# A change to a kernel

A Trainium2 kernel in Tile for eight cores. Each change is traced through the code before it is run; then its result is given, and at the end why.

## The inputs

From the reference program:

~~~python
D_MODEL = 1024
BATCH = 1
SEQ = 1024
DEPTH = 1
N_META = 16
CHUNK = 128
HGRN_HEADS = 4
HGRN_HEAD_DIM = 128
HGRN_WIDTH = HGRN_HEADS * HGRN_HEAD_DIM
CONV_GROUPS = 4
CONV_WIDTH_CH = 512
CONV_K = 3
MIX_WIDTH = HGRN_WIDTH + CONV_WIDTH_CH
IN_PROJ_WIDTH = 4 * HGRN_WIDTH + 3 * CONV_WIDTH_CH
N_EXPERTS = 64
TOP_K = 8
EXPERT_FF = 256
SHARED_FF = 256
ROUTED_SCALE = 2.5
EXPERT_BLOCK = 128
EPS = 1e-6
kernel_name = 'hymba_hgrn2_shortconv_moe'
_drawn_inputs = setup_float32
def setup_float32(seed: int = 0) -> dict:
    key = jax.random.key(0)
    ks = jax.random.split(key, 20)
    nrm = jax.random.normal
    return {
        'x': nrm(ks[0], (BATCH, SEQ, D_MODEL), jnp.float32),
        'meta_tokens': nrm(ks[1], (N_META, D_MODEL), jnp.float32),
        'norm_mix_g': 1.0 + 0.02 * nrm(ks[2], (DEPTH, D_MODEL), jnp.float32),
        'w_in': nrm(ks[3], (DEPTH, D_MODEL, IN_PROJ_WIDTH), jnp.float32) * D_MODEL ** -0.5,
        'lb_table': 0.5 * nrm(ks[4], (DEPTH + 1, HGRN_WIDTH), jnp.float32),
        'hgrn_norm_g': 1.0 + 0.02 * nrm(ks[5], (DEPTH, HGRN_WIDTH), jnp.float32),
        'conv_w': nrm(ks[6], (DEPTH, CONV_K, CONV_WIDTH_CH), jnp.float32) * CONV_K ** -0.5,
        'conv_norm_g': 1.0 + 0.02 * nrm(ks[7], (DEPTH, CONV_WIDTH_CH), jnp.float32),
        'w_out': nrm(ks[8], (DEPTH, MIX_WIDTH, D_MODEL), jnp.float32) * MIX_WIDTH ** -0.5,
        'norm_ffn_g': 1.0 + 0.02 * nrm(ks[9], (DEPTH, D_MODEL), jnp.float32),
        'w_router': nrm(ks[10], (DEPTH, D_MODEL, N_EXPERTS), jnp.float32) * D_MODEL ** -0.5,
        'router_bias': 0.01 * nrm(ks[11], (DEPTH, N_EXPERTS), jnp.float32),
        'w_gate_e': nrm(ks[12], (DEPTH, N_EXPERTS, D_MODEL, EXPERT_FF), jnp.float32) * D_MODEL ** -0.5,
        'w_up_e': nrm(ks[13], (DEPTH, N_EXPERTS, D_MODEL, EXPERT_FF), jnp.float32) * D_MODEL ** -0.5,
        'w_down_e': nrm(ks[14], (DEPTH, N_EXPERTS, EXPERT_FF, D_MODEL), jnp.float32) * EXPERT_FF ** -0.5,
        'w_gate_s': nrm(ks[15], (DEPTH, D_MODEL, SHARED_FF), jnp.float32) * D_MODEL ** -0.5,
        'w_up_s': nrm(ks[16], (DEPTH, D_MODEL, SHARED_FF), jnp.float32) * D_MODEL ** -0.5,
        'w_down_s': nrm(ks[17], (DEPTH, SHARED_FF, D_MODEL), jnp.float32) * SHARED_FF ** -0.5,
        'norm_final_g': 1.0 + 0.02 * nrm(ks[18], (D_MODEL,), jnp.float32),
    }
def setup_float32(seed=0):
    import zlib
    import numpy as np
    out = dict(_drawn_inputs(seed))
    spreads = {}
    factors = {}
    for name, (base, spread) in spreads.items():
        noise = np.random.default_rng([zlib.crc32(name.encode()), seed]).standard_normal(out[name].shape)
        drawn = base * np.exp(spread * noise) if base else spread * noise
        out[name] = __import__('jax').numpy.asarray(drawn.astype(out[name].dtype))
    for name, factor in factors.items():
        out[name] = (out[name] * factor).astype(out[name].dtype)
    return out
def setup_inputs():
    return {k: jnp.asarray(v).astype(jnp.bfloat16) for k, v in setup_float32(0).items()}
~~~

## The kernel

This version passes the check below. Parts that the changes do not touch are left out, as marked.

~~~python
import numpy as np
import concourse.bass as bass
from concourse import mybir
from concourse.kernels.custom_comms.mesh import (
    tile_mesh_allgather_device,
    tile_mesh_alltoall_device,
    tile_mesh_reducescatter_device,
)
F32 = mybir.dt.float32
F16 = mybir.dt.float16
BF16 = mybir.dt.bfloat16
U8 = mybir.dt.uint8
# ... lines 13 to 17 left out
PSUM = bass.MemoryType.PSUM
GROUPS = [list(range(8))]
# ... lines 20 to 22 left out
H = 16
NT = 512
T = H + NT
TOK = 1024
CAP = 192
NCH = CAP // 16
# ... lines 29 to 71 left out
def kernel(tc, ins, outs):
# ... lines 73 to 79 left out
    mask_d = nc.inline_tensor(m16, name="c_m16")
# ... lines 81 to 97 left out
    def after(ins, *deps):
        for d in deps:
            tc.add_manual_dep(
                ins.ins,
                d.ins.name,
                mybir.DependencyInfo(mybir.DependencyClass.Sync, mybir.DependencyReason.DATA),
                reason="pacing",
            )
        return ins
    with ExitStack() as st:
        P = st.enter_context(tc.tile_pool(name="const", bufs=1))
        W = st.enter_context(tc.tile_pool(name="wts", bufs=1))
        MX = ExitStack()
        M = MX.enter_context(tc.tile_pool(name="mix", bufs=1))
        MS = MX.enter_context(tc.tile_pool(name="mixs", bufs=2))
        xt = []
        for i in range(4):
            t = M.tile([128, 1024], BF16, name=f"xt{i}")
            nc.sync.dma_start(out=t[:], in_=x[bass.ds(s_half * 512 + i * 128, 128), :])
            xt.append(t)
        ident = P.tile([128, 128], F16, name="ident")
        nc.scalar.dma_start(out=ident[:], in_=ident_d[:, :])
        xh_m = M.tile([16, 1024], BF16, name="xh_m")
        xh_x = M.tile([16, 1024], BF16, name="xh_x")
        nc.scalar.dma_start(out=xh_m[:], in_=ins["meta_tokens"][:, :])
        nc.scalar.dma_start(out=xh_x[:], in_=x[496:512, :])
        halfm = P.tile([128, 1], F32, name="halfm")
        nc.sync.dma_start(out=halfm[:], in_=half_d[bass.ds(sp, 1)].rearrange("o p c -> (o p) c"))
# ... lines 126 to 135 stand in the diff
            nc.sync.dma_start(
                out=win[:, :, g, :],
# ... lines 138 to 144 stand in the diff
        nc.sync.dma_start(out=wout[:], in_=ins["w_out"][0].rearrange("(k p) n -> p k n", p=128))
        wr = W.tile([128, 8, 64], BF16, name="wr")
        nc.sync.dma_start(out=wr[:], in_=ins["w_router"][0].rearrange("(k p) n -> p k n", p=128))
        gffn = P.tile([128, 1024], BF16, name="gffn")
        nc.sync.dma_start(out=gffn[:], in_=ins["norm_ffn_g"][0:1, :].to_broadcast([128, 1024]))
        rbias = P.tile([128, 64], BF16, name="rbias")
        nc.sync.dma_start(out=rbias[:], in_=ins["router_bias"][0:1, :].to_broadcast([128, 64]))
        k16 = P.tile([128, c16.shape[1]], F16, name="k16")
        nc.sync.dma_start(out=k16[:], in_=c16_d[:, :])
# ... lines 154 to 168 stand in the diff
            b = pool.tile([128, 8, 256], BF16, name=f"wue{e}")
            c = pool.tile([128, 2, 1024], BF16, name=f"wde{e}")
            for t, n in ((a, "w_gate_e"), (b, "w_up_e"), (c, "w_down_e")):
                d = nc.sync.dma_start(out=t[:], in_=ins[n][0, e].rearrange("(k p) n -> p k n", p=128))
                after(d, *deps)
            wge.append(a)
            wue.append(b)
            wde.append(c)
# ... lines 177 to 182 left out
        one1 = P.tile([128, 1], F32, name="one1")
        nc.gpsimd.memset(one1[:], 1.0)
        epst = P.tile([128, 1], F32, name="epst")
        nc.gpsimd.memset(epst[:], EPS)
        z16 = P.tile([128, 512], F16, name="z16")
        nc.gpsimd.memset(z16[:], 0.0)
        h1 = P.tile([128, 1024], F32, name="h1")
        xT2 = P.tile([128, 8, 128], F16, name="xT2")
        xrow = P.tile([128, 1024], F16, name="xrow")
        gates = P.tile([128, 64], F16, name="gates")
        vT = P.tile([128, 32], F32, name="vT")
        def rstd_of(ss, n, dst):
            nc.scalar.activation(dst, ss, ACT.Ln, scale=1.0 / n, bias=epst[0 : dst.shape[0], :])
# ... lines 196 to 213 stand in the diff
                nc.vector.tensor_scalar_add(lb[:, 0:1], lb[:, 0:1], 1.0)
                nc.vector.reciprocal(lb[:, 0:1], lb[:, 0:1])
                nc.vector.tensor_scalar(lb[:, 1:2], lb[:, 0:1], -1.0, 1.0, op0=ALU.mult, op1=ALU.add)
# ... lines 217 to 249 stand in the diff
                        for k in range(8):
                            nc.tensor.matmul(
                                p_[:, j, 0 : a1 - a0],
                                lhsT=win[:, k, g, :],
                                rhs=xT[:, k, a0:a1],
                                start=(k == 0),
                                stop=(k == 7),
                            )
                    return p_
                def halves(t, p_, fn):
                    for j, (a0, a1) in enumerate(SPL):
                        fn(t[:, a0:a1], p_[:, j, 0 : a1 - a0])
                ez = M.tile([128, T], F32, name="ez")
                halves(ez, proj(1), lambda o, i_: nc.scalar.activation(o, i_, ACT.Exp, scale=-1.0))
                nc.scalar.activation(ez[:], ez[:], ACT.Ln, bias=one1[:])
                nc.scalar.activation(ez[:], ez[:], ACT.Exp, scale=-1.0)
                lf = M.tile([128, T], F32, name="lf")
                nc.scalar.activation(lf[:], ez[:], ACT.Ln, scale=omlb, bias=lbf)
                kk = M.tile([128, T], F32, name="kk")
                nc.vector.tensor_scalar(kk[:], ez[:], nomlb, omlb, op0=ALU.mult, op1=ALU.add)
                nc.vector.tensor_scalar_mul(kk[:, 0:H], kk[:, 0:H], hm1[:])
                b = M.tile([128, T], F32, name="b")
                nc.vector.tensor_tensor_scan(
                    b[:], one1[:, 0:1].to_broadcast([128, T]), lf[:], 0.0, op0=ALU.mult, op1=ALU.add
                )
                bx = b[:, H:T]
                kx = kk[:, H:T]
                b0 = b[:, H - 1 : H + 384 : 128]
                bend = b[:, H + 127 : T : 128]
                q = M.tile([128, T], F32, name="q")
                halves(q, proj(0), lambda o, i_: nc.scalar.copy(o, i_))
                qx = q[:, H:T]
                pvt = ps.tile([128, 4, 128], F32, name="b5")
                for i in range(4):
                    for k in range(8):
                        nc.tensor.matmul(
                            pvt[:, i, :],
                            lhsT=xT[:, k, H + i * 128 : H + (i + 1) * 128],
                            rhs=win[:, k, 2, :],
# ... lines 289 to 303 stand in the diff
                    bend.unsqueeze(2).to_broadcast([128, 4, 128]),
                    bx.rearrange("p (c t) -> p c t", c=4),
                    op=ALU.subtract,
                )
                nc.vector.tensor_tensor(
# ... lines 309 to 326 stand in the diff
                pdS = ps.tile([128, 4, 128], F32, name="b5")
                pdh = ps.tile([128, 128], F32, name="b7")
# ... lines 329 to 334 stand in the diff
                for c in range(4):
                    nc.vector.scalar_tensor_tensor(
                        S16[:] if c == 3 else S[:, c + 1, :],
                        S[:, c, :],
                        dcc[:, 0, c : c + 1],
                        pdS[:, c, :],
                        op0=ALU.mult,
                        op1=ALU.add,
# ... lines 343 to 371 stand in the diff
                            pA[s0 : s0 + L, c, s0 + L : s0 + 2 * L],
                            lhsT=kt_[:, n, :],
                            rhs=qt_[:, n, :],
# ... lines 375 to 389 stand in the diff
                    )
# ... lines 391 to 448 stand in the diff
                )
                Sall = M.tile([128, 4, 128], F16, name="Sall")
                for c in range(4):
# ... lines 452 to 477 stand in the diff
                sq = M.tile([128, 1024], BF16, name="sq2")
                for j in range(2):
                    for a in (1, 0):
                        for h in range(4):
# ... lines 482 to 488 left out
                for j in range(2):
                    js = slice(j * 512, (j + 1) * 512)
                    nc.vector.tensor_tensor(h1[:, js], po[:, j, :], xown[:, js], op=ALU.add)
                    nc.scalar.activation(sq[:, js], h1[:, js], ACT.Square, accum_out=ss2[:, j : j + 1])
                ss = MS.tile([128, 1], F32, name="ssx")
                nc.vector.tensor_add(ss[:], ss2[:, 0:1], ss2[:, 1:2])
                rs = MS.tile([128, 1], F32, name="rsx")
                rstd_of(ss[:], 1024, rs[:])
                pt = psD.tile([128, 8, 128], F16, name="pt")
                for j in range(2):
                    js = slice(j * 512, (j + 1) * 512)
                    nc.vector.scalar_tensor_tensor(
                        xrow[:, js], h1[:, js], rs[:], gffn[:, js], op0=ALU.mult, op1=ALU.mult
                    )
                    for k in range(j * 4, j * 4 + 4):
                        nc.tensor.transpose(pt[:, k, :], xrow[:, k * 128 : (k + 1) * 128], ident[:])
                    nc.vector.tensor_copy(xT2[:, j * 4 : j * 4 + 4, :], pt[:, j * 4 : j * 4 + 4, :])
                tile_mesh_allgather_device(
                    tc, rows_d[:, :], xrow[:], "R p f -> S (R p) f", replica_groups=GROUPS
# ... lines 508 to 512 left out
                nc.scalar.activation(sc[:], pl[:], ACT.Exp, scale=-1.0)
# ... lines 514 to 528 left out
                nc.vector.tensor_scalar(gates[:], mk[:], gsum[:], 2.5, op0=ALU.mult, op1=ALU.mult)
        with tc.tile_pool(name="moe", bufs=1) as Q, tc.tile_pool(name="moes", bufs=2) as QS:
            gR = Q.tile([128, 8, 8], F16, name="gR")
            tile_mesh_alltoall_device(
                tc, gR[:], gates[:].rearrange("p (s e) -> p s e", s=8), replica_groups=GROUPS
            )
            tc.keep_in_program_order(nc.scalar.preload_act_table_set("silu_and_others"))
            rowi = Q.tile([128, 2, 8], U32, name="rowi")
            rowg = Q.tile([128, 2, 8], U32, name="rowg")
            RW = Q.tile([128, 2, 2, 8], F32, name="RW")
            with tc.tile_pool(name="psI", bufs=1, space=PSUM) as psI:
                ps = psI.tile([128, 4, 128], F32, name="pgu0")
                for j in range(4):
                    w = wgs if j < 2 else wus
                    for k in range(8):
                        nc.tensor.matmul(
                            ps[:, j, :],
# ... lines 546 to 550 left out
                sl = Q.tile([128, 2, 128], F32, name="sl")
                nc.scalar.activation(sl[:], ps[:, 0:2, :], ACT.Silu)
                hs = Q.tile([128, 2, 128], BF16, name="hs")
                nc.vector.tensor_tensor(hs[:], sl[:], ps[:, 2:4, :], op=ALU.mult)
                pd = psI.tile([128, 2, 512], F32, name="pds")
                for j in range(2):
                    for f in range(2):
                        nc.tensor.matmul(
                            pd[:, j, :],
                            lhsT=hs[:, f, :],
                            rhs=wds[:, f, j * 512 : (j + 1) * 512],
                            start=(f == 0),
                            stop=(f == 1),
                        )
# ... lines 565 to 572 stand in the diff
                    after(
                        nc.scalar.dma_start(
                            out=part_d[lo:hi, :].rearrange("(r p) c -> p r c", p=128),
                            in_=zt[:].unsqueeze(1).to_broadcast([128, 4, 1024]),
                        ),
                        g_ms,
                    )
                after(nc.scalar.dma_start(out=part_d[TOK : TOK + 128, :], in_=zt[:]), g_ms)
                after(nc.scalar.dma_start(out=part_d[TOK + 128 : TOK + CAP, :], in_=zt[0 : CAP - 128, :]), g_ms)
                pp = psI.tile([128, 8, 8], F32, name="pp")
                nc.tensor.matmul(pp[:], lhsT=C16("tri"), rhs=Ms[:], start=True, stop=False)
                for tt in range(7):
                    nc.tensor.matmul(
                        pp[:, tt + 1 : 8, :],
                        lhsT=C16("ones"),
                        rhs=Ms[:, tt : tt + 1, :].to_broadcast([128, 7 - tt, 8]),
# ... lines 589 to 591 left out
                pos = Q.tile([128, 64], I32, name="pos")
                nc.vector.scalar_tensor_tensor(
# ... lines 594 to 597 left out
                    op0=ALU.mult,
                    op1=ALU.add,
                )
                jp = Q.tile([128, 64], I32, name="jp")
                nc.vector.tensor_scalar(jp[:], pos[:], 15, None, op0=ALU.bitwise_and)
                jc = Q.tile([128, 64], I32, name="jc")
                nc.vector.tensor_scalar(jc[:], pos[:], 4, None, op0=ALU.arith_shift_right)
                A = Q.tile([128, 64, 16], F16, name="A")
# ... lines 606 to 620 left out
                nc.vector.tensor_tensor(
                    B[:, :, 0, :, :],
                    B0v,
                    C16("tok8").unsqueeze(2).unsqueeze(3).to_broadcast([128, 8, 8, NCH]),
                    op=ALU.mult,
                )
                nc.vector.tensor_tensor(
                    B[:, :, 1, :, :], B0v, gR[:].unsqueeze(3).to_broadcast([128, 8, 8, NCH]), op=ALU.mult
                )
                pD = psI.tile([128, 2, 8, NCH], F32, name="pDi")
                for tt in range(8):
                    nc.tensor.matmul(
                        pD[:],
# ... lines 634 to 638 left out
                Dm = Q.tile([128, 2, 8, NCH], F16, name="Dm")
                nc.vector.tensor_tensor(
                    Dm[:],
                    pD[:],
                    C16("emask").unsqueeze(1).unsqueeze(3).to_broadcast([128, 2, 8, NCH]),
                    op=ALU.mult,
# ... lines 645 to 647 left out
                LM = Q.tile([128, 2, 8, NCH], F32, name="LM")
                nc.vector.tensor_tensor(
                    LM[:],
                    pL[:],
                    C32("cmask").unsqueeze(1).unsqueeze(2).to_broadcast([128, 2, 8, NCH]),
                    op=ALU.mult,
                )
                for b_, (c0, c1) in enumerate(((0, 8), (8, NCH))):
# ... lines 656 to 662 stand in the diff
                    RW[:, 0],
                    0.0,
                    C32("dump").unsqueeze(2).to_broadcast([128, 2, 8]),
                    op0=ALU.is_equal,
                    op1=ALU.mult,
                )
                nc.vector.tensor_tensor(rowi[:], t3[:], t2[:], op=ALU.add)
            with tc.tile_pool(name="psE", bufs=1, space=PSUM) as psE:
# ... lines 671 to 674 left out
                xrt = [
                    [Q.tile([128, 1024], F16, name=f"xr{b_}_{i}") for b_ in range(2)] for i in range(3)
                ]
                hbuf = [Q.tile([128, 2, 256], BF16, name=f"h_{i}") for i in range(2)]
                for i in range(2):
                    nc.gpsimd.memset(hbuf[i][:, :, CAP:256], 0.0)
                def gather(e):
                    xr[e] = []
                    for b_, (r0, n) in enumerate(BLK):
                        g = xrt[e % 3][b_]
                        nc.gpsimd.indirect_dma_start(
# ... lines 686 to 688 left out
                            in_offset=bass.IndirectOffsetOnAxis(ap=rowg[:, b_, e : e + 1], axis=0),
# ... lines 690 to 692 left out
                def transp(e):
                    g = QS.tile([128, 8, CAP], F16, name="xg")
                    for h in range(2):
                        pt = psE.tile([128, 4, 2, 128], F16, name=f"pt{h}")
                        for k in range(4):
                            kk_ = h * 4 + k
                            for b_, (r0, n) in enumerate(BLK):
                                nc.tensor.transpose(
                                    pt[:, k, b_, :],
                                    xr[e][b_][:, kk_ * 128 : (kk_ + 1) * 128],
                                    ident[:],
                                )
                        src = pt[:].rearrange("p k b j -> p k (b j)")[:, :, 0:CAP]
                        if h == 0:
                            nc.vector.tensor_copy(g[:, 0:4, :], src)
                        else:
                            nc.scalar.copy(g[:, 4:8, :], src)
                    xg[e] = g
                def gate_up(e):
                    pg = psE.tile([128, 2, CAP], F32, name="pg")
                    pu = psE.tile([128, 2, CAP], F32, name="pu")
                    for w, p_ in ((wge[e], pg), (wue[e], pu)):
# ... lines 715 to 719 left out
                                    rhs=xg[e][:, k, :],
                                    start=(k == 0),
                                    stop=(k == 7),
                                )
# ... lines 724 to 730 stand in the diff
                        pd = psF.tile([128, 2, 512], F32, name=f"pd{b_}")
                        for j in range(2):
                            for f in range(2):
                                nc.tensor.matmul(
# ... lines 735 to 744 left out
                        else:
                            nc.scalar.mul(ye[0:n, :], pd[0:n].rearrange("p a b -> p (a b)"), g_)
                        sc_ = nc.gpsimd.indirect_dma_start(
# ... lines 748 to 751 left out
                            compute_op=ALU.add,
                        )
                        if b_ == 1:
                            tc.declare_no_dep(sc_.ins, first.ins, reason="the two row blocks of an expert are disjoint")
                        else:
# ... lines 757 to 762 stand in the diff
                for e in range(8):
                    if e + 1 < 8:
                        gate_up(e + 1)
# ... lines 766 to 770 left out
            aR = Q.tile([128, 8, 1024], BF16, name="aR")
            tile_mesh_alltoall_device(
                tc, aR[:], part_d[0:TOK, :], "R (S p) c -> S p R c", replica_groups=GROUPS
            )
            tc.keep_in_program_order(nc.scalar.preload_act_table_set("natural_log_exp_and_others"))
            identb2 = Q.tile([128, 128], BF16, name="identb2")
            nc.vector.tensor_copy(identb2[:], ident[:])
            with tc.tile_pool(name="psG", bufs=1, space=PSUM) as psG:
# ... lines 779 to 789 left out
            sq = Q.tile([128, 1024], F32, name="sqf")
            ss = QS.tile([128, 1], F32, name="ssf")
            nc.scalar.activation(sq[:], h1[:], ACT.Square, accum_out=ss[:])
            rs = QS.tile([128, 1], F32, name="rsf")
            rstd_of(ss[:], 1024, rs[:])
            of = Q.tile([128, 1024], BF16, name="of")
            nc.vector.scalar_tensor_tensor(of[:], h1[:], rs[:], gfin[:], op0=ALU.mult, op1=ALU.mult)
            oA = Q.tile([128, 8, 1024], BF16, name="aR")
            tile_mesh_allgather_device(tc, oA[:], of[:], "R p f -> S p R f", replica_groups=GROUPS)
            nc.sync.dma_start(out=out[0].rearrange("(r p) n -> p r n", p=128), in_=oA[:])
~~~

## The check

Each version is built for the chip and then run in the instruction-level simulator with its race detector on. The run must end, and the outputs must be finite and agree with the reference within bounds. A version can fail by a data race, a semaphore race, a deadlock, NaN or inf, wrong values, a read of memory that it has not written, or a refusal by the build. The simulator fills memory that was never written with NaN and refuses most reads of bytes that still belong to an earlier tile. Tile gives a tile its slot at its first write; tiles of one tag take their slots in the order in which the code first writes them, while other ready work may be reordered; a deadlock over slots is found when the kernel is built.

## Change 1, to the kernel above

~~~diff
--- before.py
+++ after.py
@@ -126,10 +126,10 @@
         vecs = P.tile([32, 128], BF16, name="vecs")
         nc.vector.memset(vecs[:], 0.0)
         nc.scalar.dma_start(out=vecs[0:8, :], in_=ins["norm_mix_g"][0].rearrange("(k p) -> k p", p=128))
-        nc.scalar.dma_start(out=vecs[16:18, :], in_=ins["lb_table"][:, :])
-        nc.scalar.dma_start(out=vecs[18:19, :], in_=ins["hgrn_norm_g"][:, :])
-        nc.scalar.dma_start(out=vecs[19:20, :], in_=ins["conv_norm_g"][:, :])
-        nc.scalar.dma_start(out=vecs[20:23, :], in_=ins["conv_w"][0])
+        nc.gpsimd.dma_start(out=vecs[16:18, :], in_=ins["lb_table"][:, :])
+        nc.gpsimd.dma_start(out=vecs[18:19, :], in_=ins["hgrn_norm_g"][:, :])
+        nc.gpsimd.dma_start(out=vecs[19:20, :], in_=ins["conv_norm_g"][:, :])
+        nc.gpsimd.dma_start(out=vecs[20:23, :], in_=ins["conv_w"][0])
         win = M.tile([128, 8, 7, 128], BF16, name="win")
         win_d = ins["w_in"][0].rearrange("(k p) (g h c) -> p k g h c", p=128, g=7, h=4)
         for g in (1, 0, 2, 5, 6, 4, 3):
@@ -138,7 +138,7 @@
                 in_=win_d[:, :, g, bass.ds(s_head, 1), :].rearrange("p k o c -> p k (o c)"),
             )
         mask = P.tile([128, 128], U8, name="mask")
-        nc.scalar.dma_start(out=mask[:], in_=mask_d[:, :])
+        nc.sync.dma_start(out=mask[:], in_=mask_d[:, :])
         xown = P.tile([128, 1024], BF16, name="xown")
         nc.sync.dma_start(out=xown[:], in_=x[bass.ds(sp * 128, 128), :])
         wout = M.tile([128, 8, 1024], BF16, name="wout")
@@ -154,15 +154,18 @@
         k32 = P.tile([128, c32.shape[1]], F32, name="k32")
         nc.sync.dma_start(out=k32[:], in_=c32_d[:, :])
         wgs = W.tile([128, 8, 256], BF16, name="wgs")
-        nc.sync.dma_start(out=wgs[:], in_=ins["w_gate_s"][0].rearrange("(k p) n -> p k n", p=128))
         wus = W.tile([128, 8, 256], BF16, name="wus")
-        nc.sync.dma_start(out=wus[:], in_=ins["w_up_s"][0].rearrange("(k p) n -> p k n", p=128))
         wds = W.tile([128, 2, 1024], BF16, name="wds")
-        nc.sync.dma_start(out=wds[:], in_=ins["w_down_s"][0].rearrange("(k p) n -> p k n", p=128))
         gfin = P.tile([128, 1024], BF16, name="gfin")
-        nc.sync.dma_start(
-            out=gfin[:], in_=ins["norm_final_g"].rearrange("(o n) -> o n", o=1).to_broadcast([128, 1024])
-        )
+        def load_shared(*deps):
+            for t, n in ((wgs, "w_gate_s"), (wus, "w_up_s"), (wds, "w_down_s")):
+                after(nc.sync.dma_start(out=t[:], in_=ins[n][0].rearrange("(k p) n -> p k n", p=128)), *deps)
+            after(
+                nc.sync.dma_start(
+                    out=gfin[:], in_=ins["norm_final_g"].rearrange("(o n) -> o n", o=1).to_broadcast([128, 1024])
+                ),
+                *deps,
+            )
         wge, wue, wde = [], [], []
         def load_expert(pool, e, *deps):
             a = pool.tile([128, 8, 256], BF16, name=f"wge{e}")
@@ -196,18 +199,50 @@
             nc.scalar.activation(dst, dst, ACT.Exp, scale=-0.5)
         with MX:
             xT = M.tile([128, 8, T], F16, name="xT")
-            with tc.tile_pool(name="psM", bufs=1, space=PSUM) as ps:
+            with tc.tile_pool(name="psM", bufs=1, space=PSUM) as ps, tc.manual_schedule(
+                engines={mybir.EngineType.PE, mybir.EngineType.Activation, mybir.EngineType.DVE}
+            ):
+                SPL = ((0, H + 256), (H + 256, T))
+                wps = ps.tile([128, 512], F32, name="b6")
+                def warm(n):
+                    for _ in range(n):
+                        nc.tensor.matmul(wps[:], lhsT=z16[:, 0:128], rhs=z16[:], start=True, stop=True)
+                warm(14)
+                hm1 = M.tile([128, 1], F32, name="hm1")
+                nc.vector.tensor_scalar(hm1[:], halfm[:], -1.0, 1.0, op0=ALU.mult, op1=ALU.add)
                 xh = M.tile([16, 1024], BF16, name="xh")
-                hm1 = M.tile([128, 1], F32, name="hm1")
-                nc.gpsimd.tensor_scalar(hm1[:], halfm[:], -1.0, 1.0, op0=ALU.mult, op1=ALU.add)
-                nc.gpsimd.tensor_scalar_mul(xh[:], xh_m[:], hm1[0:16, :])
-                nc.gpsimd.tensor_scalar_mul(xh_x[:], xh_x[:], halfm[0:16, :])
-                nc.gpsimd.tensor_add(xh[:], xh[:], xh_x[:])
-                pv = ps.tile([128, 32], BF16, name="b5")
+                nc.vector.tensor_scalar_mul(xh[:], xh_m[:], hm1[0:16, :])
+                nc.vector.scalar_tensor_tensor(
+                    xh[:], xh_x[:], halfm[0:16, :], xh[:], op0=ALU.mult, op1=ALU.add
+                )
                 identb = M.tile([32, 32], BF16, name="identb")
                 nc.vector.tensor_copy(identb[:], ident[0:32, 0:32])
-                nc.tensor.transpose(pv[:], vecs[:], identb[:])
-                nc.vector.tensor_copy(vT[:], pv[:])
+                for n_, i in enumerate((1, 2, 0, 3, 4)):
+                    src = xh if i == 0 else xt[i - 1]
+                    n = 16 if i == 0 else 128
+                    ss = MS.tile([128, 1], F32, name="ss", bufs=4)
+                    sq = MS.tile([128, 1024], BF16, name="sq", bufs=1)
+                    nc.scalar.activation(sq[0:n, :], src[0:n, :], ACT.Square, accum_out=ss[0:n, :])
+                    rs = MS.tile([128, 1], F32, name="rs", bufs=4)
+                    rstd_of(ss[0:n, :], 1024, rs[0:n, :])
+                    xn = MS.tile([128, 1024], F16, name="xn")
+                    nc.vector.tensor_scalar_mul(xn[0:n, :], src[0:n, :], rs[0:n, :])
+                    pt = ps.tile([128, 8, 128], F16, name=f"b{7 + n_ % 2}")
+                    for k in range(8):
+                        nc.tensor.transpose(pt[:, k, 0:n], xn[0:n, k * 128 : (k + 1) * 128], ident[0:n, 0:n])
+                    if n_ == 0:
+                        pv = ps.tile([128, 32], BF16, name="b5")
+                        nc.tensor.transpose(pv[:], vecs[:], identb[:])
+                        nc.vector.tensor_copy(vT[:], pv[:])
+                    if n_ < 3:
+                        warm(3)
+                    c0 = 0 if i == 0 else H + (i - 1) * 128
+                    nc.vector.tensor_tensor(
+                        xT[:, :, c0 : c0 + n],
+                        pt[:, :, 0:n],
+                        vT[:, 0:8].unsqueeze(2).to_broadcast([128, 8, n]),
+                        op=ALU.mult,
+                    )
                 lb = M.tile([128, 4], F32, name="lb")
                 nc.vector.tensor_sub(lb[:, 0:1], vT[:, 17:18], vT[:, 16:17])
                 nc.scalar.activation(lb[:, 0:1], lb[:, 0:1], ACT.Exp)
@@ -217,33 +252,6 @@
                 nc.vector.tensor_scalar_mul(lb[:, 2:3], lb[:, 1:2], -1.0)
                 nc.vector.tensor_scalar_max(lb[:, 3:4], lb[:, 0:1], 4.5e-5)
                 omlb, nomlb, lbf = lb[:, 1:2], lb[:, 2:3], lb[:, 3:4]
-                for i in (1, 2, 0, 3, 4):
-                    src = xh if i == 0 else xt[i - 1]
-                    n = 16 if i == 0 else 128
-                    ss = MS.tile([128, 1], F32, name="ss", bufs=4)
-                    if i in (2, 4):
-                        sq = MS.tile([128, 1024], BF16, name="sqv", bufs=1)
-                        nc.vector.scalar_tensor_tensor(
-                            sq[0:n, :], src[0:n, :], 1.0, src[0:n, :], op0=ALU.mult, op1=ALU.mult, accum_out=ss[0:n, :]
-                        )
-                    else:
-                        sq = MS.tile([128, 1024], BF16, name="sq", bufs=1)
-                        nc.scalar.activation(sq[0:n, :], src[0:n, :], ACT.Square, accum_out=ss[0:n, :])
-                    rs = MS.tile([128, 1], F32, name="rs", bufs=4)
-                    rstd_of(ss[0:n, :], 1024, rs[0:n, :])
-                    xn = MS.tile([128, 1024], F16, name="xn")
-                    nc.vector.tensor_scalar_mul(xn[0:n, :], src[0:n, :], rs[0:n, :])
-                    pt = ps.tile([128, 8, 128], F16, name=f"b{7 + i % 2}")
-                    for k in range(8):
-                        nc.tensor.transpose(pt[:, k, 0:n], xn[0:n, k * 128 : (k + 1) * 128], ident[0:n, 0:n])
-                    c0 = 0 if i == 0 else H + (i - 1) * 128
-                    nc.vector.tensor_tensor(
-                        xT[:, :, c0 : c0 + n],
-                        pt[:, :, 0:n],
-                        vT[:, 0:8].unsqueeze(2).to_broadcast([128, 8, n]),
-                        op=ALU.mult,
-                    )
-                SPL = ((0, H + 256), (H + 256, T))
                 def proj(g):
                     p_ = ps.tile([128, 2, 512], F32, name="pp", bufs=2)
                     for j, (a0, a1) in enumerate(SPL):
@@ -289,15 +297,17 @@
                             start=(k == 0),
                             stop=(k == 7),
                         )
-                vv = M.tile([128, 4, 128], F16, name="vv")
-                nc.scalar.copy(vv[:], pvt[:])
                 pvh = ps.tile([16, 128], F32, name="b6")
                 for k in range(8):
                     nc.tensor.matmul(
                         pvh[:], lhsT=xT[:, k, 0:H], rhs=win[:, k, 2, :], start=(k == 0), stop=(k == 7)
                     )
+                vv = M.tile([128, 4, 128], F16, name="vv")
+                nc.scalar.copy(vv[:], pvt[:])
                 vh = M.tile([16, 128], F16, name="vh")
                 nc.scalar.copy(vh[:], pvh[:])
+                u = M.tile([128, T], F32, name="u")
+                halves(u, proj(5), lambda o, i_: nc.scalar.copy(o, i_))
                 ed = M.tile([128, T], F32, name="ed")
                 nc.vector.tensor_tensor(
                     ed[:, H:T].rearrange("p (c t) -> p c t", c=4),
@@ -309,18 +319,47 @@
                     ed[:, 0:H], b[:, H - 1 : H].to_broadcast([128, H]), b[:, 0:H], op=ALU.subtract
                 )
                 nc.scalar.activation(ed[:], ed[:], ACT.Exp)
+                LV = (64, 32, 16)
+                lev = {}
+                for L in LV:
+                    nb = NT // (2 * L)
+                    bv = bx.rearrange("p (n a l) -> p n a l", a=2, l=L)
+                    ref = bv[:, :, 0, L - 1 : L].to_broadcast([128, nb, L])
+                    ek = M.tile([128, nb, L], F32, name=f"ek{L}")
+                    eq = M.tile([128, nb, L], F32, name=f"eq{L}")
+                    nc.gpsimd.tensor_tensor(eq[:], bv[:, :, 1, :], ref, op=ALU.subtract)
+                    lev[L] = (ek, eq, nb, bv, ref)
+                def lev_sub(L):
+                    ek, eq, nb, bv, ref = lev[L]
+                    nc.vector.tensor_tensor(ek[:], ref, bv[:, :, 0, :], op=ALU.subtract)
+                def lev_exp(L):
+                    ek, eq, nb, bv, ref = lev[L]
+                    nc.scalar.activation(ek[:], ek[:], ACT.Exp)
+                    nc.scalar.activation(eq[:], eq[:], ACT.Exp)
+                def lev_mul(L):
+                    ek, eq, nb, bv, ref = lev[L]
+                    kv = kx.rearrange("p (n a l) -> p n a l", a=2, l=L)
+                    qv = qx.rearrange("p (n a l) -> p n a l", a=2, l=L)
+                    kt_ = M.tile([128, nb, L], F16, name=f"kt{L}")
+                    qt_ = M.tile([128, nb, L], F16, name=f"qt{L}")
+                    nc.vector.tensor_mul(kt_[:], ek[:], kv[:, :, 0, :])
+                    nc.gpsimd.tensor_mul(qt_[:], eq[:], qv[:, :, 1, :])
+                    return kt_, qt_
+                lev_sub(64)
                 dcc = M.tile([128, 2, 4], F32, name="dcc")
                 nc.vector.tensor_tensor(dcc[:, 0, :], bend, b0, op=ALU.subtract)
                 nc.vector.tensor_tensor(
                     dcc[:, 1, :], b0, b[:, H - 1 : H].to_broadcast([128, 4]), op=ALU.subtract
                 )
-                nc.scalar.activation(dcc[:], dcc[:], ACT.Exp)
                 kh = M.tile([128, T], F16, name="kh")
                 nc.vector.tensor_mul(kh[:], ed[:], kk[:])
+                nc.scalar.activation(dcc[:], dcc[:], ACT.Exp)
+                lev_exp(64)
                 pkt = ps.tile([128, 5, 128], F16, name="b6")
                 for c in range(4):
                     nc.tensor.transpose(pkt[:, c, :], kh[:, H + c * 128 : H + (c + 1) * 128], ident[:])
                 nc.tensor.transpose(pkt[0:16, 4, :], kh[:, 0:H], ident[:])
+                lev_sub(32)
                 khT = M.tile([128, 5, 128], F16, name="khT")
                 nc.vector.tensor_copy(khT[:, 0:4, :], pkt[:, 0:4, :])
                 nc.vector.tensor_copy(khT[0:16, 4, :], pkt[0:16, 4, :])
@@ -329,6 +368,9 @@
                 nc.tensor.matmul(pdh[:], lhsT=khT[0:16, 4, :], rhs=vh[:], start=True, stop=True)
                 for c in range(4):
                     nc.tensor.matmul(pdS[:, c, :], lhsT=khT[:, c, :], rhs=vv[:, c, :], start=True, stop=True)
+                lev_sub(16)
+                lev_exp(32)
+                pcv = proj(6)
                 S = M.tile([128, 5, 128], F32, name="S")
                 S16 = M.tile([128, 128], F16, name="S16")
                 nc.vector.tensor_copy(S[:, 0, :], pdh[:])
@@ -343,29 +385,50 @@
                     )
                 stR = M.tile([128, 8, 128], F16, name="stR")
                 tile_mesh_allgather_device(tc, stR[:], S16[:], "R p f -> S p R f", replica_groups=GROUPS)
+                for j, (a0, a1) in enumerate(SPL):
+                    nc.vector.tensor_tensor(u[:, a0:a1], u[:, a0:a1], pcv[:, j, 0 : a1 - a0], op=ALU.mult)
+                kq = {64: lev_mul(64)}
+                lev_exp(16)
+                bv = bx.rearrange("p (n l) -> p n l", l=16)
+                ref = bv[:, :, 7:8].to_broadcast([128, 32, 16])
+                ekd = M.tile([128, 32, 16], F32, name="ekd")
+                eqd = M.tile([128, 32, 16], F32, name="eqd")
+                nc.vector.tensor_tensor(ekd[:], ref, bv, op=ALU.subtract)
+                kq[32] = lev_mul(32)
+                qe = M.tile([128, 4, 128], F32, name="qe")
+                nc.gpsimd.tensor_tensor(
+                    qe[:],
+                    bx.rearrange("p (c t) -> p c t", c=4),
+                    b0.unsqueeze(2).to_broadcast([128, 4, 128]),
+                    op=ALU.subtract,
+                )
+                nc.scalar.activation(eqd[:], ekd[:], ACT.Exp, scale=-1.0)
+                nc.scalar.activation(ekd[:], ekd[:], ACT.Exp)
+                pb = proj(4)
+                yc = M.tile([128, NT], F32, name="yc")
+                nc.vector.tensor_scalar_mul(yc[:], u[:, H - 2 : T - 2], vT[:, 20:21])
+                kq[16] = lev_mul(16)
+                nc.gpsimd.tensor_mul(eqd[:], eqd[:], qx.rearrange("p (n l) -> p n l", l=16))
+                nc.vector.scalar_tensor_tensor(
+                    yc[:], u[:, H - 1 : T - 1], vT[:, 21:22], yc[:], op0=ALU.mult, op1=ALU.add
+                )
+                nc.vector.tensor_mul(ekd[:], ekd[:], kx.rearrange("p (n l) -> p n l", l=16))
+                nc.scalar.activation(qe[:], qe[:], ACT.Exp)
+                nc.vector.scalar_tensor_tensor(
+                    yc[:], u[:, H:T], vT[:, 22:23], yc[:], op0=ALU.mult, op1=ALU.add
+                )
+                for j, (a0, a1) in enumerate(SPL):
+                    o0 = max(a0, H)
+                    ysl = slice(o0 - H, a1 - H)
+                    nc.vector.tensor_tensor(yc[:, ysl], yc[:, ysl], pb[:, j, o0 - a0 : a1 - a0], op=ALU.mult)
                 pA = ps.tile([128, 4, 128], F32, name="b8")
-                pD = ps.tile([128, 4, 128], F32, name="b7")
                 nc.tensor.matmul(
                     pA[:].rearrange("p c t -> p (c t)"), lhsT=z16[:, 0:128], rhs=z16[:], start=True, stop=True
                 )
-                for L in (64, 32, 16):
-                    nb = NT // (2 * L)
-                    bv = bx.rearrange("p (n a l) -> p n a l", a=2, l=L)
-                    kv = kx.rearrange("p (n a l) -> p n a l", a=2, l=L)
-                    qv = qx.rearrange("p (n a l) -> p n a l", a=2, l=L)
-                    ref = bv[:, :, 0, L - 1 : L].to_broadcast([128, nb, L])
-                    ek = MS.tile([128, nb, L], F32, name="ekl")
-                    eq = MS.tile([128, nb, L], F32, name="eql")
-                    nc.vector.tensor_tensor(ek[:], ref, bv[:, :, 0, :], op=ALU.subtract)
-                    nc.gpsimd.tensor_tensor(eq[:], bv[:, :, 1, :], ref, op=ALU.subtract)
-                    nc.scalar.activation(ek[:], ek[:], ACT.Exp)
-                    nc.scalar.activation(eq[:], eq[:], ACT.Exp)
-                    kt_ = MS.tile([128, nb, L], F16, name="ktl")
-                    qt_ = MS.tile([128, nb, L], F16, name="qtl")
-                    nc.vector.tensor_mul(kt_[:], ek[:], kv[:, :, 0, :])
-                    nc.gpsimd.tensor_mul(qt_[:], eq[:], qv[:, :, 1, :])
+                for L in LV:
+                    kt_, qt_ = kq[L]
                     per = 128 // (2 * L)
-                    for n in range(nb):
+                    for n in range(NT // (2 * L)):
                         c, j = n // per, n % per
                         s0 = j * 2 * L
                         nc.tensor.matmul(
@@ -375,15 +438,14 @@
                             start=True,
                             stop=True,
                         )
-                bv = bx.rearrange("p (n l) -> p n l", l=16)
-                ref = bv[:, :, 7:8].to_broadcast([128, 32, 16])
-                ekd = M.tile([128, 32, 16], F32, name="ekd")
-                eqd = M.tile([128, 32, 16], F32, name="eqd")
-                nc.vector.tensor_tensor(ekd[:], ref, bv, op=ALU.subtract)
-                nc.scalar.activation(eqd[:], ekd[:], ACT.Exp, scale=-1.0)
-                nc.scalar.activation(ekd[:], ekd[:], ACT.Exp)
-                nc.vector.tensor_mul(ekd[:], ekd[:], kx.rearrange("p (n l) -> p n l", l=16))
-                nc.gpsimd.tensor_mul(eqd[:], eqd[:], qx.rearrange("p (n l) -> p n l", l=16))
+                pg_ = proj(3)
+                eg = M.tile([128, NT], F32, name="eg")
+                for j, (a0, a1) in enumerate(SPL):
+                    o0 = max(a0, H)
+                    nc.scalar.activation(eg[:, o0 - H : a1 - H], pg_[:, j, o0 - a0 : a1 - a0], ACT.Exp, scale=-1.0)
+                nc.scalar.activation(eg[:], eg[:], ACT.Ln, bias=one1[:])
+                nc.scalar.activation(eg[:], eg[:], ACT.Exp, scale=-1.0)
+                pD = ps.tile([128, 4, 128], F32, name="b7")
                 for c in range(4):
                     nc.tensor.matmul(
                         pD[:, c, :], lhsT=ekd[:, c * 8 : c * 8 + 8, :], rhs=eqd[:, c * 8 : c * 8 + 8, :], start=True, stop=True
@@ -391,58 +453,20 @@
                 Sc = M.tile([128, 4, 128], F16, name="Sc")
                 nc.scalar.copy(Sc[:], pA[:])
                 nc.vector.copy_predicated(Sc[:], mask[:].unsqueeze(1).to_broadcast([128, 4, 128]), pD[:])
-                qe = M.tile([128, 4, 128], F32, name="qe")
-                nc.gpsimd.tensor_tensor(
-                    qe[:],
-                    bx.rearrange("p (c t) -> p c t", c=4),
-                    b0.unsqueeze(2).to_broadcast([128, 4, 128]),
-                    op=ALU.subtract,
-                )
-                nc.scalar.activation(qe[:], qe[:], ACT.Exp)
                 qh = M.tile([128, 4, 128], F16, name="qh")
                 nc.gpsimd.tensor_mul(qh[:], qe[:], qx.rearrange("p (c t) -> p c t", c=4))
+                for j, (a0, a1) in enumerate(SPL):
+                    o0 = max(a0, H)
+                    gsl = slice(o0 - H, a1 - H)
+                    nc.vector.scalar_tensor_tensor(
+                        eg[:, gsl], eg[:, gsl], vT[:, 18:19], pg_[:, j, o0 - a0 : a1 - a0], op0=ALU.mult, op1=ALU.mult
+                    )
                 def groupnorm(pss, src, n, dst):
                     sq = MS.tile([128, NT], BF16, name="gsq", bufs=1)
                     nc.scalar.activation(sq[:], src, ACT.Square)
                     nc.tensor.matmul(pss[:], lhsT=onesb[:], rhs=sq[:], start=True, stop=True)
                     nc.scalar.activation(dst, pss[:], ACT.Ln, scale=1.0 / n, bias=epst[:])
                     nc.scalar.activation(dst, dst, ACT.Exp, scale=-0.5)
-                u = M.tile([128, T], F32, name="u")
-                halves(u, proj(5), lambda o, i_: nc.scalar.copy(o, i_))
-                pcv = proj(6)
-                for j, (a0, a1) in enumerate(SPL):
-                    nc.vector.tensor_tensor(u[:, a0:a1], u[:, a0:a1], pcv[:, j, 0 : a1 - a0], op=ALU.mult)
-                yc = M.tile([128, NT], F32, name="yc")
-                y1 = M.tile([128, NT], F32, name="ez")
-                y2 = M.tile([128, NT], F32, name="lf")
-                nc.scalar.mul(yc[:], u[:, H - 2 : T - 2], vT[:, 20:21])
-                nc.scalar.mul(y1[:], u[:, H - 1 : T - 1], vT[:, 21:22])
-                nc.gpsimd.tensor_scalar_mul(y2[:], u[:, H:T], vT[:, 22:23])
-                nc.gpsimd.tensor_add(y1[:], y1[:], yc[:])
-                nc.gpsimd.tensor_add(yc[:], y1[:], y2[:])
-                bs = M.tile([128, T], F32, name="ed")
-                halves(bs, proj(4), lambda o, i_: nc.scalar.copy(o, i_))
-                nc.gpsimd.tensor_mul(yc[:], yc[:], bs[:, H:T])
-                gs = M.tile([128, T], F32, name="gs")
-                halves(gs, proj(3), lambda o, i_: nc.scalar.copy(o, i_))
-                eg = M.tile([128, NT], F32, name="eg")
-                nc.scalar.activation(eg[:], gs[:, H:T], ACT.Exp, scale=-1.0)
-                nc.scalar.activation(eg[:], eg[:], ACT.Ln, bias=one1[:])
-                nc.scalar.activation(eg[:], eg[:], ACT.Exp, scale=-1.0)
-                nc.gpsimd.tensor_mul(eg[:], eg[:], gs[:, H:T])
-                pcn = ps.tile([128, NT], F32, name="b6")
-                rc = M.tile([128, NT], F32, name="rr")
-                groupnorm(pcn, yc[:], 128, rc[:])
-                yS = M.tile([128, 2, 8, 128], F16, name="yS")
-                nc.gpsimd.tensor_scalar_mul(yc[:], yc[:], vT[:, 19:20])
-                nc.gpsimd.tensor_mul(
-                    yS[:, 1, 0:4, :],
-                    yc[:].rearrange("p (j t) -> p j t", j=4),
-                    rc[:].rearrange("p (j t) -> p j t", j=4),
-                )
-                nc.gpsimd.tensor_copy(yS[:, 1, 4:8, :], yS[:, 1, 0:4, :])
-                yR = M.tile([128, 2, 8, 128], F16, name="yR")
-                tile_mesh_alltoall_device(tc, yR[:, 1], yS[:, 1], replica_groups=GROUPS)
                 Sin = M.tile([128, 128], F32, name="Sin")
                 nc.vector.tensor_scalar_mul(
                     Sin[:], stR[:, bass.ds(v_head, 1), :].rearrange("p o f -> p (o f)"), halfm[:]
@@ -452,26 +476,45 @@
                     g_st = nc.vector.scalar_tensor_tensor(
                         Sall[:, c, :], Sin[:], dcc[:, 1, c : c + 1], S[:, c, :], op0=ALU.mult, op1=ALU.add
                     )
+                load_shared(g_st)
                 pO = ps.tile([128, 4, 128], F32, name="b5")
                 for c in range(4):
                     nc.tensor.matmul(pO[:, c, :], lhsT=vv[:, c, :], rhs=Sc[:, c, :], start=True, stop=False)
                     nc.tensor.matmul(pO[:, c, :], lhsT=Sall[:, c, :], rhs=qh[:, c, :], start=False, stop=True)
                 pOf = pO[:].rearrange("p c t -> p (c t)")
-                ro = M.tile([128, NT], F32, name="rr")
-                pcn2 = ps.tile([128, NT], F32, name="b6")
+                yS = M.tile([128, 2, 8, 128], F16, name="yS")
+                yR = M.tile([128, 2, 8, 128], F16, name="yR")
+                pcn = ps.tile([128, NT], F32, name="b6")
+                rc = M.tile([128, NT], F32, name="rc")
+                groupnorm(pcn, yc[:], 128, rc[:])
+                ro = M.tile([128, NT], F32, name="ro")
+                pcn2 = ps.tile([128, NT], F32, name="b8")
                 groupnorm(pcn2, pOf, 128, ro[:])
+                nc.vector.scalar_tensor_tensor(
+                    yS[:, 1, 0:4, :],
+                    yc[:].rearrange("p (j t) -> p j t", j=4),
+                    vT[:, 19:20],
+                    rc[:].rearrange("p (j t) -> p j t", j=4),
+                    op0=ALU.mult,
+                    op1=ALU.mult,
+                )
+                nc.gpsimd.tensor_copy(yS[:, 1, 4:8, :], yS[:, 1, 0:4, :])
+                tile_mesh_alltoall_device(tc, yR[:, 1], yS[:, 1], replica_groups=GROUPS)
                 oe = M.tile([128, NT], F32, name="oe")
-                nc.vector.scalar_tensor_tensor(oe[:], pOf, vT[:, 18:19], eg[:], op0=ALU.mult, op1=ALU.mult)
-                nc.vector.tensor_tensor(yS[:, 0, 0:4, :], ro[:].rearrange("p (j t) -> p j t", j=4), oe[:].rearrange("p (j t) -> p j t", j=4), op=ALU.mult)
-                nc.gpsimd.tensor_tensor(yS[:, 0, 4:8, :], ro[:].rearrange("p (j t) -> p j t", j=4), oe[:].rearrange("p (j t) -> p j t", j=4), op=ALU.mult)
+                nc.vector.tensor_tensor(oe[:], pOf, eg[:], op=ALU.mult)
+                nc.vector.tensor_tensor(
+                    yS[:, 0, 0:4, :],
+                    ro[:].rearrange("p (j t) -> p j t", j=4),
+                    oe[:].rearrange("p (j t) -> p j t", j=4),
+                    op=ALU.mult,
+                )
+                nc.vector.tensor_copy(yS[:, 0, 4:8, :], yS[:, 0, 0:4, :])
+                warm(16)
                 tile_mesh_alltoall_device(tc, yR[:, 0], yS[:, 0], replica_groups=GROUPS)
             yL = M.tile([128, 2, 4, 128], F16, name="yL")
             nc.vector.tensor_copy(yL[:, 1], yR[:, 1, bass.ds(v_half4, 4), :])
             g_y = nc.vector.tensor_copy(yL[:, 0], yR[:, 0, bass.ds(v_half4, 4), :])
-            load_expert(W, 0, g_st)
-            load_expert(W, 1, g_y)
-            for e in range(2, 4):
-                load_expert(W, e, g_y)
+            load_expert(W, 0, g_y)
             with tc.tile_pool(name="psD", bufs=1, space=PSUM) as psD:
                 po = psD.tile([128, 2, 512], F32, name="po")
                 ss2 = M.tile([128, 2], F32, name="ss2")
@@ -565,8 +608,6 @@
                 nc.vector.tensor_tensor(h1[:], h1[:], pd[:].rearrange("p a b -> p (a b)"), op=ALU.add)
                 Ms = Q.tile([128, 8, 8], F16, name="Ms")
                 g_ms = nc.vector.tensor_scalar(Ms[:], gR[:], 0.0, None, op0=ALU.is_gt)
-                for e in (4, 5, 6, 7):
-                    load_expert(Q, e, g_ms)
                 zt = Q.tile([128, 1024], BF16, name="zt")
                 nc.gpsimd.memset(zt[:], 0.0)
                 for lo, hi in ((0, TOK // 2), (TOK // 2, TOK)):
@@ -656,7 +697,7 @@
                     nc.vector.reduce_sum(RW[:, :, b_, :], LM[:, :, :, c0:c1], axis=mybir.AxisListType.X)
                 t3 = Q.tile([128, 2, 8], F32, name="t3")
                 nc.vector.tensor_scalar(t3[:], RW[:, 0], 0.125, -1.0, op0=ALU.mult, op1=ALU.add)
-                nc.vector.tensor_scalar_max(rowg[:], t3[:], 0.0)
+                g_rw = nc.vector.tensor_scalar_max(rowg[:], t3[:], 0.0)
                 t2 = Q.tile([128, 2, 8], F32, name="t2")
                 nc.vector.scalar_tensor_tensor(
                     t2[:],
@@ -724,7 +765,9 @@
                     s_ = QS.tile([128, 2, CAP], F32, name="s_")
                     nc.scalar.activation(s_[:], pg[:], ACT.Silu)
                     h_ = hbuf[e % 2]
-                    nc.vector.tensor_tensor(h_[:, :, 0:CAP], s_[:], pu[:], op=ALU.mult)
+                    g_h = nc.vector.tensor_tensor(h_[:, :, 0:CAP], s_[:], pu[:], op=ALU.mult)
+                    if e + 3 < 8:
+                        load_expert(W if e == 0 else Q, e + 3, g_h)
                     hx[e] = h_
                 def down(e):
                     for b_, (r0, n) in enumerate(BLK):
@@ -757,6 +800,8 @@
                             first = sc_
                 for e in range(3):
                     gather(e)
+                load_expert(W, 1, g_rw)
+                load_expert(W, 2, g_rw)
                 transp(0)
                 gate_up(0)
                 transp(1)
~~~

### Trace

1. The diff, hunk by hunk.
 - Hunk 1: four loads into `vecs` rows 16 to 22 move from the scalar queue to the gpsimd queue.
 - Hunk 2: the `mask` load moves to sync.
 - Hunk 3: the loads of `wgs`, `wus`, `wds`, `gfin` move into `load_shared(*deps)`.
 - Hunk 4: psM opens with `tc.manual_schedule` for PE, Activation and DVE. New `wps` has tag `b6`, with `warm(14)` and three `warm(3)`. The norm loop moves up, with `pt` in `b7`/`b8` and `pv` in `b5`.
 - Hunk 5: the old loop goes; `SPL` moves up.
 - Hunk 6: `pvh` (`b6`) comes before the `vv` copy; `u` from `proj(5)` moves up.
 - Hunks 7 to 9: `lev_*` helpers with own names per level; `pcv = proj(6)` early.
 - Hunks 10 to 12: `yc`, `pb`, `eg`, `pg_` read straight from PSUM; `pD` in `b7` is made later; the old conv block goes.
 - Hunk 13: `load_shared(g_st)`, `pcn` in `b6`, `pcn2` in `b8`, `rc` and `ro` apart, `warm(16)`, `load_expert(W, 0, g_y)`.
 - Hunks 14 to 17: experts 1 and 2 load after `g_rw`, expert e + 3 after `g_h`.

2. Loads to `vecs`. `nc.vector.memset(vecs[:], 0.0)` writes all 32 rows, then DMAs write rows 0 to 7 and 16 to 22. Does the change of queue lose an order? Tile tracks the write-after-write on the tile and makes the semaphores, and the dtypes agree, so neither queue nor cast matters. `pv` reads rows 8 to 15 as zeros. Closed by the memset line.

3. PSUM space in psM. `pp` is [128, 2, 512] F32, 4096 bytes per partition, two banks, with `bufs=2`: four banks. `b5`, `b6`, `b7`, `b8` are one bank each: `pt` is 8*128*2 = 2048 bytes, `wps` is 512*4 = 2048. The sum is 8 banks, which the Trainium skill's PSUM page gives as the whole of a partition. So `b6` has exactly one slot, and no bank is left over.

4. `pp` under program order. The calls are `proj(1)`, `proj(0)`, `proj(5)`, `proj(6)`, `proj(4)`, `proj(3)`. Does a matmul wait on a reader that sits behind it in a cycle? `proj(5)` needs the slot of `proj(1)`, read by the first Exp halves; `proj(6)` needs that of `proj(0)`, read by the `q` copies; `proj(4)` needs that of `proj(5)`, read by the `u` copies, all earlier on ACT. `proj(3)` needs that of `pcv`, read by the DVE multiply into `u`, earlier than `proj(3)` and dependent only on earlier PE work. This one closes.

5. Tags `b5`, `b7`, `b8`. `b7`: `pt` for n_ = 0, 2, 4, then `pdh`, then `pD`. The `pdh` reader is `nc.vector.tensor_copy(S[:, 0, :], pdh[:])`, ahead of `pD`. `b8`: `pt` for n_ = 1, 3, then `pA`, then `pcn2`; `pA` is read by `nc.scalar.copy(Sc[:], pA[:])`, ahead of `groupnorm(pcn2, ...)`. `b5`: `pv`, `pvt`, `pdS`, `pO`; the readers are the copies to `vT` and `vv` and the `S` update, each ahead of the next first write. All three chains run forward.

6. Tag `b6`. The tiles in code order are `wps`, `pvh`, `pkt`, `pcn`. `wps` is first written by `warm(14)`:
 `nc.tensor.matmul(wps[:], lhsT=z16[:, 0:128], rhs=z16[:], start=True, stop=True)`.
 It is written again by `warm(3)` at n_ = 0, 1, 2, making 14 + 9 = 23 matmuls. Then `pvh[:]` is first written in its eight-matmul loop.
 Is `wps` finished by then? `warm` closes over `wps`, and no printed line binds that name again. Near the end of the same block stands `warm(16)`, after `nc.vector.tensor_copy(yS[:, 0, 4:8, :], yS[:, 0, 0:4, :])`. These sixteen matmuls write the same `wps` tile, so it has 39 accessors, the last 16 of them behind `pvh`, `pkt` and `pcn`.

7. The consequence, by slots. A tile's release depends on all its accessors, so the slot of `wps` is free only after matmul 39. `pvh` shares that tag, and the pool has `bufs=1`, so its first matmul must wait for that release. PE stands in `manual_schedule`, which by its name and engine set keeps the written order, so matmuls 24 to 39 come after the `pvh` matmuls. The cycle is: `pvh` waits for the release of `wps`; the release waits for `warm(16)`; `warm(16)` stands behind `pvh` on PE.

8. Could the scheduler escape by moving `warm(16)` forward? Its operands are only `z16` and `wps`, so as data it is ready early. The pin to code order on PE forbids the move. If PE were not pinned, the sixteen matmuls could run before `pvh` and the slot would come free. The pin therefore decides, and the `engines={mybir.EngineType.PE, ...}` line names PE. A second possibility is that the slot is given over early, so that the late `wps` writes strike `pcn`'s slot; the release rule excludes it, as it waits for every accessor. With a slot deadlock the build is where it is met.

9. Remaining data flow. `xT` reads `vT[:, 0:8]`, and at n_ = 0 the `pv` transpose and copy precede the multiply. `hm1` reads `halfm`, loaded before. `yc` reads `u[:, H - 2 : T - 2]`, columns 14 to 525, all written by the `u` multiply over 0 to 527. With `SPL` = (0, 272), (272, 528), `eg` takes columns 0 to 255 and 256 to 511, from `pg_` offsets 16 and 0. Complete.

10. GpSimd operands. The skill forbids GpSimd any PSUM access. `eq`, `qt_`, `qe`, `eqd`, `qh` and the `yS` copy read SBUF tiles only. On DVE, `yc` with `pb` and `eg` with `pg_` have one PSUM tensor each. Legal.

11. Experts. Lists are filled by `append`: 0 after `g_y`, 1 and 2 after `g_rw`, then `gate_up(0)` appends 3, `gate_up(1)` appends 4, and `gate_up(4)` appends 7. `gate_up(e)` for e = 3 reads `wge[3]`, appended at `gate_up(0)`. Experts 0 to 3 stay in `W`, 4 to 7 in `Q`, as before, and `load_expert` puts the expert number in each tile's name, so no slot is shared. `load_shared(g_st)` stands ahead of the first reads of `wgs`. This part is sound.

12. Weighing. Data flow, banks and operands hold; the `b6` tag does not. The call `warm(16)` keeps `wps` alive past three later tiles of a one-slot tag while PE order is fixed, which is certain on every schedule. The forecast is a slot deadlock found at build.

Verdict before the run: it deadlocks (chance of passing: 4 in 100).

### Result

The version deadlocked.

~~~text
concourse.bass_interp.DeadlockException: Deadlock detected!
Tile b6_395 (needed by I-396, InstMatmult from kernel.py::302) is waiting for a slot of tag 'b6' (without tag= or offset=, a tile's tag is its name) of pool 'psM' (bufs=1); all of that tag's slots are held by b6_181.
If the tiles on a line above must be live at the same time, raise bufs= for their tag or give some of them another tag.
Core 0, ins I-397, InstMatmult from kernel.py::302 deadlocked waiting for instruction I-396, InstMatmult from kernel.py::302 to start in instruction I-397
Core 0, ins I-398, InstMatmult from kernel.py::302 deadlocked waiting for instruction I-397, InstMatmult from kernel.py::302 to start in instruction I-398
Core 0, ins I-407, InstTensorCopy from kernel.py::308 deadlocked waiting for instruction I-403, InstMatmult from kernel.py::302 to complete in instruction I-407
Core 0, ins I-410, InstMatmult from kernel.py::259 deadlocked waiting for instruction I-403, InstMatmult from kernel.py::302 to start in instruction I-410
Core 0, ins I-411, InstMatmult from kernel.py::259 deadlocked waiting for instruction I-410, InstMatmult from kernels/tile
~~~

## Trying a fix

Steps 6 and 7 found this: `b6_181` is `wps`, `b6_395` is `pvh`, and `I-396` is the first of its eight matmuls, stuck behind the release that `warm(16)` delays. The late matmuls need a tile of their own; tag `b7`, last held by `pD`, serves.

~~~diff
--- before.py
+++ after.py
@@ -205,7 +205,7 @@
                 SPL = ((0, H + 256), (H + 256, T))
                 wps = ps.tile([128, 512], F32, name="b6")
-                def warm(n):
+                def warm(n, t=wps):
                     for _ in range(n):
-                        nc.tensor.matmul(wps[:], lhsT=z16[:, 0:128], rhs=z16[:], start=True, stop=True)
+                        nc.tensor.matmul(t[:], lhsT=z16[:, 0:128], rhs=z16[:], start=True, stop=True)
                 warm(14)
                 hm1 = M.tile([128, 1], F32, name="hm1")
@@ -510,5 +510,6 @@
                 )
                 nc.vector.tensor_copy(yS[:, 0, 4:8, :], yS[:, 0, 0:4, :])
-                warm(16)
+                wps2 = ps.tile([128, 512], F32, name="b7")
+                warm(16, wps2)
                 tile_mesh_alltoall_device(tc, yR[:, 0], yS[:, 0], replica_groups=GROUPS)
             yL = M.tile([128, 2, 4, 128], F16, name="yL")
~~~

`wps` now ends with its 23rd matmul, before `pvh` on PE. `wps2` waits only for `copy_predicated` reading `pD`, which needs no later PE work. Tag `b7` keeps one bank, so the total stays at eight. No printed line reads the warm results, so values are untouched. The remaining risk is a fault that the deadlock hid, in the pinned order around the collectives or in late expert loads into `W`; the printed chains run forward, so passing is likely. Chance of passing: 87 in 100.

The patched version passed the check.

The pass confirms that the late write to `wps` was the fault and that the check finds no second fault behind it; the patched version was not run on a chip. The patch cures it and keeps all 39 warm matmuls. It gives up no overlap: the `pO` matmuls, earlier on PE, already wait for `Sc`, which `copy_predicated` writes from `pD`. By the same rule a fresh tile of tag `b6` after `pcn` should serve too.

## Why change 1 failed

The deciding rule is Tile's release rule, that a tile holds its slot until its last accessor; the message shows only that the slot is still held. With `bufs=1` and PE in `tc.manual_schedule`, an access to `wps` written after `pvh` cannot run first. Before the change no `wps` existed: the `b6` tiles `pvh`, `pkt`, `pcn` and `pcn2` each had their last reader before the next one's first write.

On a chip. The build stops while the instructions are being ordered, so no program exists and nothing reaches a chip.

The trace in hindsight. Steps 6 and 7 decided it, and their count of 23 matmuls before `pvh` and 16 after, 39 in all, holds.

Step 1 misnumbers the hunks: the diff has sixteen, not seventeen. What it puts in hunks 10 to 12 stands in hunks 9 to 11, what it puts in hunk 13 stands in hunk 12, and what it puts in hunks 14 to 17 stands in hunks 13 to 16. Nothing later rests on these numbers. The result settles the doubt of step 8: no reordering freed the slot, and the slot was not given over early. Step 7 took the pinning of PE from the name and engine set of `manual_schedule`; the deadlock fits that reading.

The patched version differs only in the tile that `warm(16)` writes, so its pass in the simulator bears out the closings of steps 2 to 5 and 9 to 11, with one more tile at the end of the `b7` chain of step 5. Step 11 rested partly on left-out lines for the readers of the shared weights.

To carry over. When a closure or a late call reuses a tile of a one-slot tag, list every access to that tile in code order and look for another tile of the tag first written between two of them, above all where `manual_schedule` fixes the engine's order.
